# A change to a kernel

A Trainium2 kernel in raw Bass. Each change is traced through the code before it is run; then its result is given, and at the end why.

## The inputs

From the reference program:

~~~python
D_MODEL = 2048
BATCH = 1
SEQ = 256
DEPTH = 1
N_MEM = 256
MLA_HEADS = 16
QK_NOPE_DIM = 128
QK_ROPE_DIM = 64
V_HEAD_DIM = 128
KV_LORA_RANK = 512
QK_HEAD_DIM = QK_NOPE_DIM + QK_ROPE_DIM
SOFTMAX_SCALE = QK_HEAD_DIM ** -0.5
ROPE_THETA = 10000.0
Q_BLOCK = 128
LRU_WIDTH = D_MODEL
LRU_BLOCKS = 16
LRU_BLOCK_DIM = LRU_WIDTH // LRU_BLOCKS
LRU_CONV_WIDTH = 4
LRU_C = 8.0
X_HEADS = 4
X_HEAD_DIM = 128
D_FF = 5632
FFN_CONV_WIDTH = 3
EPS = 1e-6
Q_COLS = MLA_HEADS * QK_HEAD_DIM
IN_SIZES = (Q_COLS, KV_LORA_RANK, QK_ROPE_DIM, LRU_WIDTH, LRU_WIDTH, D_MODEL, D_MODEL)
IN_COLS = sum(IN_SIZES)
IN_SPLIT_IDX = tuple(int(v) for v in np.cumsum(IN_SIZES)[:-1])
kernel_name = "hybrid_mla_rglru_gated_merge_layer"
~~~

The reference program's inputs, by name, type and shape:

~~~text
x: float32 [1, 256, 2048]
mem: float32 [1, 256, 2048]
positions: int32 [1, 256]
g_pre_mix: float32 [1, 2048]
g_post_mix: float32 [1, 2048]
w_in: float32 [1, 2048, 11840]
g_ckv: float32 [1, 512]
w_ukv: float32 [1, 512, 4096]
w_o_mla: float32 [1, 2048, 2048]
w_conv_lru: float32 [1, 4, 2048]
b_conv_lru: float32 [1, 2048]
w_rg: float32 [1, 16, 128, 128]
b_rg: float32 [1, 16, 128]
w_ig: float32 [1, 16, 128, 128]
b_ig: float32 [1, 16, 128]
lru_lambda: float32 [1, 2048]
w_o_lru: float32 [1, 2048, 2048]
w_out: float32 [1, 2048, 2048]
g_pre_x: float32 [1, 2048]
g_post_x: float32 [1, 2048]
g_mem: float32 [1, 2048]
w_cq: float32 [1, 2048, 512]
w_ck: float32 [1, 2048, 512]
w_cv: float32 [1, 2048, 512]
w_co: float32 [1, 512, 2048]
g_pre_ffn: float32 [1, 2048]
g_post_ffn: float32 [1, 2048]
w_up: float32 [1, 2048, 11264]
w_fconv: float32 [1, 3, 11264]
b_fconv: float32 [1, 11264]
w_down: float32 [1, 5632, 2048]
~~~

## The kernel

This version passes the check below. Parts that the changes do not touch are left out, as marked.

~~~python
from contextlib import ExitStack
import concourse.bass as bass
from concourse import mybir
F32 = mybir.dt.float32
F32R = mybir.dt.float32r
I32 = mybir.dt.int32
ALU = mybir.AluOpType
ACT = mybir.ActivationFunctionType
AX = mybir.AxisListType.X
P = 128
D = 2048
T = 256
KT = D // P
HEADS, NOPE, ROPE = 16, 128, 64
# ... lines 15 to 22 left out
SLOTS = 4
LEAD = 2
OFF_CKV = HEADS * QH
OFF_LX = OFF_CKV + RANK + ROPE
OFF_LY = OFF_LX + D
OFF_GM = OFF_LY + D
OFF_GL = OFF_GM + D
# ... lines 30 to 38 left out
TERMS = [(0, 0), (1, 0), (0, 1)]
XSCALE = 128 ** -0.5
Q_ORDER = [1, 2, 0]
NEG = -1e30
G_PRE_MIX, G_POST_MIX, G_PRE_X, G_POST_X, G_MEM, G_PRE_FFN, G_POST_FFN, B_CONV = range(0, 128, 16)
# ... lines 44 to 54 stand in the diff
            g += max(e, 1)
            self.used.append(g)
        self.steps, self.tiles = g, sum(ends)
# ... lines 58 to 68 stand in the diff
        return i * (16 * self.n // SLOTS) + 16 * ((self.p0 + c) // SLOTS + 1)
class Tally:
    def __init__(self, eng, sem):
        self.eng, self.sem, self.n, self.off = eng, sem, 0, 0
    def mark(self, ins):
        ins.then_inc(self.sem, 1)
        self.n += 1
        return ins
    def now(self):
        return self.off + self.n
    def wait(self):
        self.eng.wait_ge(self.sem, self.now())
    def link(self, ins):
        self.mark(ins)
        self.wait()
PH_A = Phase(None, 1, [0] * 7 + [1])
# ... lines 85 to 94 stand in the diff
PH_CV = Phase(PH_CQ, 1, [0, 2, 0, 2])
PH_CO = Phase(PH_CV, 1, [0] * 4)
PH_UP, PH_DN, _last = [], [], PH_CO
for _first, _count in GROUPS:
    PH_UP.append(Phase(_last, _count // 2, [0, 2, 0, 2]))
# ... lines 100 to 102 left out
def build(nc, a, out):
    def w3(ap):
        return ap.rearrange("(k p) c -> p k c", p=P)
    w_in, w_ukv, w_om, w_ol, w_out = (w3(a[n][0]) for n in ("w_in", "w_ukv", "w_o_mla", "w_o_lru", "w_out"))
# ... lines 107 to 113 left out
    with ExitStack() as ctx:
        def sb(name, shape, dt=F32):
            return ctx.enter_context(nc.sbuf_tensor(name, shape, dt))
        def sem(name):
            return ctx.enter_context(nc.semaphore(name))
        raw = sb("raw", [P, SLOTS, 2048])
        wsp = sb("wsp", [P, SLOTS, 2, 2048], F32R)
        hsp = sb("hsp", [P, KT, 2 * T], F32R)
        asp = sb("asp", [P, KT, 2 * T], F32R)
        big_a = sb("big_a", [P, KT, T])
        big_b = sb("big_b", [P, KT, T])
        scr = sb("scr", [P, 4096])
        cr = sb("cr", [P, 4, T])
# ... lines 127 to 133 left out
        st = sb("st", [P, 96])
        nst = sb("nst", [P, 4, 20])
        ps = ctx.enter_context(nc.psum_tensor("ps", [P, 8, 512], F32))
        def s(c, n=1):
            return scr[:, c * T:(c + n) * T]
        a_tok = big_a[:, :, :].rearrange("p (m k) t -> p m (k t)", m=2)
        b_tok = big_b[:, :, :].rearrange("p (m k) t -> p m (k t)", m=2)
# ... lines 141 to 151 left out
        PT = [scr[:, 2048 + 384 * e:2048 + 384 * e + 384] for e in range(2)]
        QRAW, QROPE, ROTT = s(11), s(12), s(13)
        QN = [s(14), s(15)]
        VC = scr[:, 768:1280].rearrange("p (m e d) -> p m e d", m=2, e=2)
        KC = [cur[:, e * T:(e + 1) * T] for e in range(2)]
# ... lines 157 to 163 stand in the diff
        g_res = scr[:, 4 * T:12 * T]
        junk, junk3 = ([scr[:, n * T:(n + 2) * T] for n in at] for at in ((0, 2), (12, 14)))
# ... lines 166 to 168 left out
        UR, UC = [s(0), s(1), s(4), s(5)], [s(2), s(3), s(6), s(7)]
        HID = [s(12), s(13)]
        landed = [sem(f"landed{n}") for n in range(SLOTS)]
        hi_done, lo_done, gemm_step = sem("hi_done"), sem("lo_done"), sem("gemm_step")
        cross_done, tile_out = sem("cross_done"), sem("tile_out")
        dve_self, pool_self = sem("dve_self"), sem("pool_self")
        x_in = [sem(f"x_in{n}") for n in range(8)]
        par_in, pos_in, gate_w_in, mem_in, x2_in = (
# ... lines 177 to 181 left out
        par_turned, par_ready = sem("par_turned"), sem("par_ready")
        x_sq, x_scaled, x_turned, x_hi, x_lo = (sem(n) for n in ("x_sq", "x_scaled", "x_turned", "x_hi", "x_lo"))
        ckv_mm, ckv_sq, ckv_out, ckv_scaled, ckv_turned, ckv_hi, ckv_lo = (
            sem(n) for n in ("ckv_mm", "ckv_sq", "ckv_out", "ckv_scaled", "ckv_turned", "ckv_hi", "ckv_lo"))
        var_ready, root_ready = sem("var_ready"), sem("root_ready")
        angle_ready, table_ready = sem("angle_ready"), sem("table_ready")
        rot_done, roped = sem("rot_done"), sem("roped")
# ... lines 189 to 200 stand in the diff
        g_mix_in, wo_mm, wo_sq, wo_gain = (sem(n) for n in ("g_mix_in", "wo_mm", "wo_sq", "wo_gain"))
        x2_out, x2_sq, x2_scale, x2_turned, x2_hi, x2_lo = (
            sem(n) for n in ("x2_out", "x2_sq", "x2_scale", "x2_turned", "x2_hi", "x2_lo"))
        g_x_in, co_mm, co_sq, co_gain, diag_made = (sem(n) for n in ("g_x_in", "co_mm", "co_sq", "co_gain", "diag_made"))
        x3_turned, x3_hi, x3_lo, x3_out, x3_sq, rr_mm = (
            sem(n) for n in ("x3_turned", "x3_hi", "x3_lo", "x3_out", "x3_sq", "rr_mm"))
# ... lines 207 to 222 left out
        def quarter(b):
            return slice(b * 512, (b + 1) * 512)
# ... lines 225 to 227 left out
        def load_rows(eng, rows):
            eng.wait_ge(prow_zero, 1)
            for tile, at, name in rows:
                src = a[name]
# ... lines 232 to 235 left out
                if name == "w_conv_lru":
                    src = src[0].rearrange("k (r c) -> (k r) c", c=P)
                elif name in ("b_rg", "b_ig"):
                    src = src[0]
                else:
                    src = src[0].rearrange("(r c) -> r c", c=P)
                n = src.shape[0]
                eng.dma_start(PROW[at:at + n, tile, :], src).then_inc(par_in, 16)
        def xst(h, n):
            at = 64 + 8 * h + 2 * n
            return st[:, at:at + 2]
        def col(base, m):
# ... lines 248 to 255 left out
        def rounds(eng, ph, body, first_apart=False, last_apart=False):
            first, n = int(first_apart), ph.trips - last_apart
            if first_apart:
                body(0)
            if n - first == 1:
                body(first)
            else:
                with eng.Fori(first, n) as i:
                    body(i)
            if last_apart:
                body(ph.trips - 1)
        @block.sync
        def _(sp):
            def piece(ph, i, c, k, cols, src):
                if not isinstance(i, int) or ph.p(i, c) >= SLOTS:
                    sp.wait_ge(lo_done, ph.p(i, c) - SLOTS + 1)
                slot = (ph.p0 + c) % SLOTS
                dst = raw[:, slot, 0:k * cols].rearrange("p (k c) -> p k c", k=k)
                sp.dma_start(dst, src).then_inc(landed[slot], 16)
            def wide(ph, i, c, w, col):
                h = KT // 2
                piece(ph, i, c, h, T, w[:, (c % 2) * h:(c % 2) * h + h, bass.ds(col, T)])
            def plain(ph, w, base=0):
                def body(i):
                    for c in range(4):
                        wide(ph, i, c, w, i * 512 + base + (c // 2) * T)
                rounds(sp, ph, body)
            def q_cols(ph, unit0):
                def body(i):
                    for c in range(4):
                        piece(ph, i, c, 4, 2 * QH, w_in[:, 4 * c:4 * c + 4, bass.ds(i * (2 * QH) + unit0 * 2 * QH, 2 * QH)])
# ... lines 287 to 299 left out
            sp.dma_start(invf[:, :], a["inv_freq"]).then_inc(pos_in, 16)
# ... lines 301 to 303 left out
            def ukv(i):
                for c in range(4):
# ... lines 306 to 324 stand in the diff
            plain(PH_CK, w_ck)
            plain(PH_CQ, w_cq)
            plain(PH_CV, w_cv)
            for c in range(4):
                piece(PH_CO, 0, c, 1, D, w_co[:, c:c + 1, :])
# ... lines 330 to 340 left out
            for m in range(2):
                for b in range(4):
                    sp.wait_ge(fin_out, 4 * m + b + 1)
                    cols = slice(b * 512, (b + 1) * 512)
# ... lines 345 to 347 left out
        def _(pe):
            last_in = {}
            def enter(ph, banks):
                need = max([last_in[b] + 1 for n, b in enumerate(banks)
                            if b in last_in and last_in[b] > ph.t0 + n - len(banks)] or [0])
                if need:
                    pe.wait_ge(tile_out, need)
                for n, b in enumerate(banks):
                    last_in[b] = ph.t_end - len(banks) + n
            def claim(ph, i, j, back=4):
                if not isinstance(i, int) or ph.t(i, j) >= back:
                    pe.wait_ge(tile_out, ph.t(i, j) + 1 - back)
            def arrive(ph, i, c):
                pe.wait_ge(lo_done, ph.p(i, c) + 1)
# ... lines 362 to 387 left out
            def wide_piece(ph, i, c, src, ready=None, paced=False):
                u, h = c // 2, c % 2
                arrive(ph, i, c)
                order = [(j, k) for k in range(8) for j in range(2)] if paced else [(j, k) for j in range(2) for k in range(8)]
                for j, k in order:
                    if k == 0 and h == 0:
                        claim(ph, i, 2 * u + j)
                    if ready and j == 0:
                        ready(8 * h + k)
                    f, l = h == 0 and k == 0, h == 1 and k == 7
                    feature_tile(ph, i, c, 2 * u + j, 2 * u + j, c, lambda part, _, k=k, j=j: wtile(c, part, 8, k, j * P),
                                 8 * h + k, 1, src, f, l, l or (h == 0 and j == 1 and k == 7))
            def wide_unit(ph, i, u, src, between=None, ready=None):
                for c in (2 * u, 2 * u + 1):
# ... lines 402 to 413 stand in the diff
                    pe.matmul(ps[:, 7, 0:P], ident[:, :], ident[:, :], start=True, stop=True)
            warm(11)
            pe.wait_ge(g_in0, 16)
            pe.transpose(ps[:, 4, 0:P], GROW, ident[:, :]).then_inc(g_turned, 1)
            def turn(src_tok, k, bank, col, done):
                for m in range(2):
                    mm = pe.transpose(ps[:, bank, col + m * P:col + (m + 1) * P], src_tok[:, m, k * P:(k + 1) * P], ident[:, :])
                mm.then_inc(done, 1)
# ... lines 422 to 496 left out
            def attention(u, between):
# ... lines 498 to 531 left out
                mm.then_inc(pv_done, 1)
            pe.wait_ge(tile_out, PH_Q0.t_end)
# ... lines 534 to 550 stand in the diff
                    if c != 2:
                        return
                    pe.wait_ge(gate_w_in, i * 32 + 32)
                    for e in range(2):
                        pe.wait_ge(conv_done, i * 2 + e + 1)
                        if not isinstance(i, int) or i:
                            pe.wait_ge(gates_act, i * 4)
                        for g in range(2):
                            mm = pe.matmul(ps[:, 4 + e, g * T:(g + 1) * T], GW[:, g, e, :], XC[e], start=True, stop=True)
                        mm.then_inc(gates_mm, 1)
                wide_unit(PH_LRU, i, 0, hsp)
# ... lines 562 to 602 stand in the diff
                    if k % 4 == 0:
                        pe.wait_ge(x2_out, k // 2 + 2)
# ... lines 605 to 748 left out
        def _(act):
            load_x(act, 1)
            def root(n, out_, in_, scale=1.0):
                act.wait_ge(var_ready, n)
                act.activation(out_, in_, ACT.Sqrt, scale=scale).then_inc(root_ready, 1)
            def hi(ph, i, c):
                p0 = ph.p0 + c
                if isinstance(i, int) and ph.p(i, c) >= PIECES:
                    return
                if c >= SLOTS and c - SLOTS < ph.n:
                    act.wait_ge(gemm_step, ph.g(i, ph.used[c - SLOTS]))
                elif not isinstance(i, int) or ph.g(i, 0) > 0:
                    act.wait_ge(gemm_step, ph.g(i, 0))
                act.wait_ge(landed[p0 % SLOTS], ph.landed(i, c))
                n = piece_size(ph, c)
                act.activation(wsp[:, p0 % SLOTS, 0, 0:n], raw[:, p0 % SLOTS, 0:n], ACT.Copy).then_inc(hi_done, 1)
            def cross(ph, i, j, slot=None, bank=None, scaled=None):
                slot = j % 4 if slot is None else slot
                bank = j % 4 if bank is None else bank
                act.wait_ge(gemm_step, ph.g(i, ph.done[j]))
                if not isinstance(i, int) or ph.t(i, j) >= 3:
                    act.wait_ge(tile_out, ph.t(i, j) - 2)
# ... lines 771 to 784 stand in the diff
                for m in range(2):
                    act.wait_ge(x_in[4 * m + b], 16)
                    act.activation(b_tok[:, m, quarter(b)], a_tok[:, m, quarter(b)], ACT.Square,
                                   accum_out=nst[:, 3, 4 * m + b:4 * m + b + 1]).then_inc(x_sq, 1)
# ... lines 789 to 837 left out
            def attention(u, ph, i, between):
# ... lines 839 to 843 left out
                for e in range(2):
                    act.wait_ge(neg_max, u * 2 + e + 1)
                    for q in range(2):
                        n = 2 * e + q
                        blk = PR[e][:, P * q:P * q + P * (q + 1)]
                        act.activation(blk, blk, ACT.Exp, bias=st[:, 12 + n:13 + n],
                                       accum_out=st[:, 16 + n:17 + n]).then_inc(exps_done, 1)
# ... lines 851 to 858 left out
                act.activation(asp[:, bass.ds(u * 2, 2), 0:T], ps[:, 6, :].rearrange("p (e t) -> p e t", e=2),
                               ACT.Copy).then_inc(o_hi, 1)
            def q_tiles(i, part):
                if part:
# ... lines 863 to 891 stand in the diff
                    act.activation(YY[e], YY[e], ACT.Gelu_apprx_tanh).then_inc(y_act, 1)
            def y_hi(i):
                for e in range(2):
                    act.wait_ge(hrg, i * 2 + e + 1)
                    act.activation(asp[:, bass.ds(i * 2 + e, 1), 0:T].rearrange("p a t -> p (a t)"), YY[e],
                                   ACT.Copy).then_inc(hrg_hi, 1)
            def lru(i):
# ... lines 899 to 919 left out
                if not isinstance(i, int) or i < ph.trips - 1:
                    for g, w in enumerate((w_rg, w_ig)):
                        act.dma_start(GW[:, g, :, :], w[:, bass.ds(i * 2 + 2, 2), :]).then_inc(gate_w_in, 16)
                hi(ph, i, 5)
                for e in range(2):
# ... lines 925 to 953 stand in the diff
                    act.activation(asp[:, k, 0:T], ps[:, 4 + (k // 2) % 4, (k % 2) * T:(k % 2 + 1) * T], ACT.Copy,
                                   scale=par[:, G_MEM + k:G_MEM + k + 1]).then_inc(mem_hi, 1)
            def square(out_, in_, norm, m, b):
                return act.activation(out_, in_, ACT.Square, accum_out=nst[:, norm, 4 * m + b:4 * m + b + 1])
# ... lines 958 to 964 left out
            def root2(n, norm, ms):
                root(n, nst[:, norm, 10 + ms.start:10 + ms.stop], nst[:, norm, 8 + ms.start:8 + ms.stop])
# ... lines 967 to 977 stand in the diff
            def x2_high(ks):
                for k in ks:
                    act.wait_ge(x2_turned, k - k % 2 + 2)
                    act.activation(hsp[:, k, 0:T], ps[:, 4 + (k // 2) % 4, (k % 2) * T:(k % 2 + 1) * T], ACT.Copy,
# ... lines 982 to 1115 left out
            for m in range(2):
                for b in range(4):
                    act.wait_ge(y_out, 8 * (len(GROUPS) - 1) + 4 * m + b + 1)
                    act.activation(sq_junk[:, b * 512:(b + 1) * 512], y_tok[:, m, b * 512:(b + 1) * 512], ACT.Square,
                                   accum_out=st[:, 40 + 4 * m + b:41 + 4 * m + b]).then_inc(fin_sq, 1)
                root(9 + m, st[:, 4 + m:5 + m], st[:, 2 + m:3 + m])
        @block.vector
        def _(dve):
            own = Tally(dve, dve_self)
            def lo(ph, i, c):
                p0 = ph.p0 + c
                if isinstance(i, int) and ph.p(i, c) >= PIECES:
                    return
                dve.wait_ge(hi_done, ph.p(i, c) + 1)
                n, slot = piece_size(ph, c), p0 % SLOTS
                dve.tensor_tensor(wsp[:, slot, 1, 0:n], raw[:, slot, 0:n], wsp[:, slot, 0, 0:n].bitcast(F32),
                                  ALU.subtract).then_inc(lo_done, 1)
# ... lines 1133 to 1139 stand in the diff
            def small_rms(n, src_sem, count):
                dve.wait_ge(src_sem, count)
                dve.tensor_scalar(st[:, 2:4], st[:, 0:2], 1.0 / D, EPS, ALU.mult, ALU.add).then_inc(var_ready, 1)
                dve.wait_ge(root_ready, n)
                newton(st[:, 2:4], st[:, 4:6], st[:, 6:8], st[:, 26:28])
            def newton(v, root_, r0, r):
# ... lines 1146 to 1149 left out
                ins = dve.tensor_tensor(r, r, r0, ALU.mult)
# ... lines 1151 to 1198 left out
            for to in (0, 64):
                ins = dve.tensor_tensor(KRAW[to:to + 64, :], ps[64:P, 4, 0:T], cr[64:P, 3, :], ALU.add)
# ... lines 1201 to 1224 left out
            def rotate(n, dst, src):
# ... lines 1226 to 1228 left out
                dve.tensor_tensor(dst, dst, ROTT, ALU.add).then_inc(roped, 1)
            lo(PH_Q0, 0, 4)
            lo(PH_Q0, 0, 5)
            def q_out(ph, i):
                low, high = slice(0, 64), slice(64, P)
# ... lines 1234 to 1240 stand in the diff
                        for src, dst, to in moves[b]:
                            ins = dve.tensor_tensor(dst[to, :], ps[src, b, 0:T], cr[src, n, :], ALU.add)
                    ins.then_inc(tile_out, 1)
# ... lines 1244 to 1265 left out
            def attention(u, ph, i, between, per=0):
# ... lines 1267 to 1286 left out
                dve.tensor_tensor(asp[:, bass.ds(u * 2, 2), T:2 * T], ps[:, 6, :].rearrange("p (e t) -> p e t", e=2),
                                  asp[:, bass.ds(u * 2, 2), 0:T].bitcast(F32), ALU.subtract).then_inc(o_lo, 1)
            n0 = own.n
            dve.wait_ge(mask_made, 2)
# ... lines 1291 to 1323 stand in the diff
                own.n, own.off = n0, i * 8
                lo(ph, i, 2)
                lo(ph, i, 3)
                for e in range(2):
                    add(ph, i, e, XR[e]).then_inc(tile_out, 1)
# ... lines 1329 to 1332 left out
                for d in (1, 2, 3):
                    for e in range(2):
                        dve.wait_ge(dve_self, own.now() - 1 + (e if d == 3 else 0))
                        ins = dve.scalar_tensor_tensor(out=XC[e][:, d:T], in0=XR[e][:, 0:T - d],
# ... lines 1337 to 1358 left out
            def y_lo(i):
                for e in range(2):
                    dve.wait_ge(hrg_hi, i * 2 + e + 1)
                    m = asp[:, bass.ds(i * 2 + e, 1), :].rearrange("p a t -> p (a t)")
# ... lines 1363 to 1388 stand in the diff
                    dve.scalar_tensor_tensor(out=asp[:, k, T:2 * T], in0=ps[:, 4 + (k // 2) % 4, (k % 2) * T:(k % 2 + 1) * T],
                                             scalar=par[:, G_MEM + k:G_MEM + k + 1], in1=asp[:, k, 0:T].bitcast(F32),
                                             op0=ALU.mult, op1=ALU.subtract).then_inc(mem_lo, 1)
            def wo_gains(ns):
                for n in ns:
                    dve.wait_ge(wo_sq, n + 1)
                    m, cols = wo_cols(n)
                    dve.tensor_tensor(b_tok[:, m, cols], ps[:, n, :], g_res[:, cols], ALU.mult).then_inc(wo_gain, 1)
            def make_diag(norm, m):
                dve.tensor_scalar(diag[m], ident[:, :], nst[:, norm, 14 + m:15 + m], None, ALU.mult).then_inc(diag_made, 1)
# ... lines 1399 to 1406 stand in the diff
                    dve.wait_ge(mem_turned, KT)
                    wo_gains(range(4))
# ... lines 1409 to 1626 left out
        def _(pool):
# ... lines 1628 to 1639 left out
            def attention(u):
                if not isinstance(u, int):
                    pool.wait_ge(pv_done, u)
                pool.tensor_copy(cur[:, :].rearrange("p (e t) -> p e t", e=2), big_a[:, bass.ds(u * 2, 2), :]).then_inc(kv_cur, 1)
                pool.tensor_copy(scr[:, 768:1280].rearrange("p (m d) -> p m d", m=2), b_tok[:, :, bass.ds(u * T, T)]).then_inc(kv_cur, 1)
                for e in range(2):
                    pool.wait_ge(sums_inv, u * 2 + e + 1)
                    for q in range(2):
                        n = 2 * e + q
                        blk = PR[e][:, P * q:P * q + P * (q + 1)]
                        inv = st[:, 20 + n:21 + n].to_broadcast([P, P * (q + 1)])
                        pool.tensor_tensor(blk, blk, inv, ALU.mult).then_inc(probs_ready, 1)
# ... lines 1652 to 1655 left out
            n0 = own.n
# ... lines 1657 to 1661 left out
            def lru(i):
# ... lines 1663 to 1665 left out
                for e in range(2):
# ... lines 1667 to 1670 left out
                    own.mark(pool.tensor_tensor(SQT[e], SQT[e], RC[e], ALU.mult))
                    own.link(pool.tensor_scalar(RC[e], RC[e], 2.0, -1.0, ALU.mult, ALU.add))
                    pool.tensor_tensor(SQT[e], SQT[e], IG[e], ALU.mult).then_inc(lru_a, 1)
                assert own.n == n0 + 6
# ... lines 1675 to 1691 stand in the diff
                        done = i * 2 + f0 + e
                        pool.wait_ge(gelu_done, done + 1)
                        pool.wait_ge(up_conv, i * 4 + 2 * f0 + 2 + e + 1)
                        if not isinstance(i, int) or f0:
# ... lines 1696 to 1716 left out
~~~

## The check

Each version is built for the chip and then run in the instruction-level simulator with its race detector on. The run must end, and the outputs must be finite and agree with the reference within bounds. A version can fail by a data race, a semaphore race, a deadlock, NaN or inf, wrong values, a read of memory that it has not written, or a refusal by the build. The simulator fills memory that was never written with NaN and refuses most reads of bytes that still belong to an earlier tile. The race detector takes semaphore waits and drains, with what follows from them, as order. Queue order serves between TensorE's matmuls and transposes, except in the row-tile case below; on another engine it does not order a compute instruction's write after an earlier compute instruction's read, whatever the distance. It also counts as data races, when nothing orders them, two engines on one PSUM bank and 32-partition quadrant, reads included; two matmuls from different row tiles of one tiling mode into one bank and quadrant; and two Pool instructions in which different Q7 cores both read or both write the same 16 partitions, the cores being counted from each operand's start partition. A wait on an engine's compute instruction covers its earlier compute instructions. Most reads of SBUF or PSUM bytes last written under another tensor's name are refused, padding included.

## Change 1, to the kernel above

~~~diff
--- before.py
+++ after.py
@@ -44,11 +44,12 @@
 W_CONV, B_RG, B_IG, LAM, G_CKV = 128, 192, 208, 224, 240
 W_F, B_F = 256, 640
 class Phase:
-    def __init__(self, after, trips, ends):
+    def __init__(self, after, trips, ends, crosses=True):
         self.trips, self.ends, self.n = trips, ends, len(ends)
         self.p0 = after.p_end if after else 0
         self.t0 = after.t_end if after else 0
         self.g0 = after.g_end if after else 0
+        self.x0 = after.x_end if after else 0
         self.used, self.done, g = [], [], 0
         for e in ends:
             self.done += [g + j + 1 for j in range(e)]
@@ -58,11 +59,14 @@
         self.p_end = self.p0 + self.n * trips
         self.t_end = self.t0 + self.tiles * trips
         self.g_end = self.g0 + self.steps * trips
+        self.x_end = self.x0 + (self.tiles * trips if crosses else 0)
         assert self.n % SLOTS == 0
     def p(self, i, c):
         return i * self.n + self.p0 + c
     def t(self, i, j):
         return i * self.tiles + self.t0 + j
+    def x(self, i, j):
+        return i * self.tiles + self.x0 + j
     def g(self, i, off):
         return i * self.steps + self.g0 + off
     def landed(self, i, c):
@@ -85,10 +89,10 @@
 PH_Q0 = Phase(PH_A, 1, [0, 0, 0, 3])
 PH_UKV = Phase(PH_Q0, 2, [4] * 4)
 PH_Q = Phase(PH_UKV, HEADS // 2 - 1, [0, 0, 0, 3])
-PH_GM = Phase(PH_Q, 4, [0, 2, 0, 2])
-PH_OM = Phase(PH_GM, 4, [0, 2, 0, 2])
+PH_GM = Phase(PH_Q, 2, [0, 0, 0, 2] * 2, crosses=False)
+PH_OM = Phase(PH_GM, 2, [0, 0, 0, 2] * 2, crosses=False)
 PH_LRU = Phase(PH_OM, 8, [0, 2, 0, 2])
-PH_OL = Phase(PH_LRU, 8, [0, 2, 0, 2])
+PH_OL = Phase(PH_LRU, 4, [0, 0, 0, 2] * 2, crosses=False)
 PH_WO = Phase(PH_OL, 4, [0] * 4)
 PH_CK = Phase(PH_WO, 1, [0, 2, 0, 2])
 PH_CQ = Phase(PH_CK, 1, [0, 2, 0, 2])
@@ -157,7 +161,7 @@
         GW = cur[:, :].rearrange("p (g e j) -> p g e j", g=2, e=2)
         XR, XC, RG, IG = ([s(n), s(n + 1)] for n in (0, 2, 4, 6))
         TH, SQT, RC, YY = ([s(n), s(n + 1)] for n in (8, 10, 12, 14))
-        OL_O, OL_G = [s(0), s(1)], [s(2), s(3)]
+        OLG = [s(0, 2), s(2, 2)]
         CVT = scr[:, 0:4 * T].rearrange("p (m d) -> p m d", m=2)
         CKT = [s(12 + j) for j in range(4)]
         RR = s(11)
@@ -189,12 +193,11 @@
         scores_done, neg_max, exps_done, sums_inv, probs_ready, probs_turned, probs_copied, pv_done, o_hi, o_lo = (
             sem(n) for n in ("scores_done", "neg_max", "exps_done", "sums_inv", "probs_ready", "probs_turned",
                              "probs_copied", "pv_done", "o_hi", "o_lo"))
-        gate_done = sem("gate_done")
         conv_done, gates_mm, gates_act, lru_t, lru_root, lru_a, lru_scan, y_act, hrg, hrg_hi, hrg_lo = (
             sem(n) for n in ("conv_done", "gates_mm", "gates_act", "lru_t", "lru_root", "lru_a", "lru_scan",
                              "y_act", "hrg", "hrg_hi", "hrg_lo"))
         lru_rc = sem("lru_rc")
-        olg_sig, merged_out, m_hi, m_lo = sem("olg_sig"), sem("merged_out"), sem("m_hi"), sem("m_lo")
+        merged_out, m_turned, m_hi, m_lo = sem("merged_out"), sem("m_turned"), sem("m_hi"), sem("m_lo")
         mem_sq, mem_scaled, mem_turned, mem_hi, mem_lo = (
             sem(n) for n in ("mem_sq", "mem_scaled", "mem_turned", "mem_hi", "mem_lo"))
         rms_ready = sem("rms_ready")
@@ -306,19 +309,26 @@
                     piece(PH_UKV, i, c, RT, 512, w_ukv[:, :, bass.ds(i * 2048 + c * 512, 512)])
             rounds(sp, PH_UKV, ukv)
             q_cols(PH_Q, 1)
-            plain(PH_GM, w_in, OFF_GM)
-            plain(PH_OM, w_om)
+            def quarter_rows(ph, i, c, w, col):
+                piece(ph, i, c, 4, 512, w[:, 4 * (c % 4):4 * (c % 4) + 4, bass.ds(col, 512)])
+            def tokens(ph, w, base=0):
+                for i in range(ph.trips):
+                    for c in range(8):
+                        quarter_rows(ph, i, c, w, i * 1024 + base + (c // 4) * 512)
+            tokens(PH_GM, w_in, OFF_GM)
+            tokens(PH_OM, w_om)
             def lru(i):
                 for c in range(4):
                     wide(PH_LRU, i, c, w_in, i * T + (OFF_LX if c < 2 else OFF_LY))
             rounds(sp, PH_LRU, lru)
             def o_lru(i):
-                for c in range(4):
-                    if c < 2:
-                        wide(PH_OL, i, c, w_in, i * T + OFF_GL)
+                for c in range(8):
+                    if c < 4:
+                        quarter_rows(PH_OL, i, c, w_in, i * 512 + OFF_GL)
                     else:
-                        wide(PH_OL, i, c, w_ol, i * 2 * P)
-            rounds(sp, PH_OL, o_lru)
+                        quarter_rows(PH_OL, i, c, w_ol, i * 512)
+            for i in range(PH_OL.trips):
+                o_lru(i)
             for p in range(16):
                 k, c0 = 2 * (p % 8), (p // 8) * 1024
                 piece(PH_WO, p // 4, p % 4, 2, 1024, w_out[:, k:k + 2, c0:c0 + 1024])
@@ -402,12 +412,22 @@
                     wide_piece(ph, i, c, src, ready, paced=ready is not None)
                     if between:
                         between(c)
-            def plain(ph, src):
-                enter(ph, [0, 1, 2, 3])
-                def body(i):
-                    for u in range(2):
-                        wide_unit(ph, i, u, src)
-                rounds(pe, ph, body)
+            def rows_mm(bank, src, k, m, c, cols, first, last):
+                for t, (part, low) in enumerate(TERMS):
+                    mm = pe.matmul(ps[:, bank, :], src[:, k, low * T + m * P:low * T + (m + 1) * P], wsp[:, c, part, cols],
+                                   start=(first and t == 0), stop=(last and t == 2))
+                return mm
+            def token_piece(ph, i, c, src, banks, back=4):
+                q, j0 = c % 4, 2 * (c // 4)
+                arrive(ph, i, c)
+                for m in range(2):
+                    if q == 0:
+                        claim(ph, i, j0 + m, back)
+                    for k in range(4):
+                        mm = rows_mm(banks[j0 % 4 + m], src, 4 * q + k, m, q, slice(k * 512, (k + 1) * 512),
+                                     q == 0 and k == 0, q == 3 and k == 3)
+                    if q == 3 or m == 1:
+                        mm.then_inc(gemm_step, 1)
             pe.wait_ge(consts_made, 2)
             def warm(count):
                 for _ in range(count):
@@ -534,17 +554,20 @@
             for n, b in enumerate(Q_ORDER):
                 last_in[b] = PH_Q.t_end - 3 + n
             rounds(pe, PH_Q, lambda i: attention(i, lambda c: q_piece(PH_Q, i, c)), first_apart=True)
-            enter(PH_GM, [0, 1, 2, 3])
-            def scores_read(k):
-                if k == 7:
-                    pe.wait_ge(neg_max, HEADS)
-            attention(HEADS // 2 - 1,
-                      lambda c: wide_piece(PH_GM, 0, c, hsp, ready=scores_read if c == 2 else None))
-            with pe.Fori(1, PH_GM.trips) as i:
-                for c in range(4):
-                    wide_piece(PH_GM, i, c, hsp)
+            gm_banks = [1, 2, 0, 3]
+            attention(HEADS // 2 - 1, lambda c: token_piece(PH_GM, 0, c, hsp, gm_banks, back=3))
+            pe.wait_ge(neg_max, HEADS)
+            for c in range(4, 8):
+                token_piece(PH_GM, 0, c, hsp, gm_banks, back=3)
+            for c in range(8):
+                token_piece(PH_GM, 1, c, hsp, gm_banks)
+            for n, b in enumerate(gm_banks):
+                last_in[b] = PH_GM.t_end - 4 + n
             pe.wait_ge(o_lo, HEADS // 2)
-            plain(PH_OM, asp)
+            enter(PH_OM, [0, 1, 2, 3])
+            for i in range(PH_OM.trips):
+                for c in range(8):
+                    token_piece(PH_OM, i, c, asp, [0, 1, 2, 3])
             enter(PH_LRU, [0, 1, 2, 3])
             def lru(i):
                 def gates(c):
@@ -562,41 +585,54 @@
                 wide_unit(PH_LRU, i, 1, hsp, between=gates)
             rounds(pe, PH_LRU, lru, first_apart=True)
             enter(PH_OL, [0, 1, 2, 3])
+            def turn_merged(ks):
+                for k in ks:
+                    if k % 4 == 0:
+                        pe.wait_ge(merged_out, 2 * (k // 4) + 2)
+                    if k >= 8 and k % 2 == 0:
+                        pe.wait_ge(m_lo, k - 6)
+                    turn(a_tok, k, 4 + k // 2 % 4, (k % 2) * T, m_turned)
             def o_lru(i):
-                wide_unit(PH_OL, i, 0, hsp)
-                pe.wait_ge(hrg_lo, KT)
-                wide_unit(PH_OL, i, 1, asp)
-            rounds(pe, PH_OL, o_lru)
-            def rows_mm(bank, src, k, m, c, cols, first, last):
-                for t, (part, low) in enumerate(TERMS):
-                    mm = pe.matmul(ps[:, bank, :], src[:, k, low * T + m * P:low * T + (m + 1) * P], wsp[:, c, part, cols],
-                                   start=(first and t == 0), stop=(last and t == 2))
-                return mm
+                last = isinstance(i, int) and i == PH_OL.trips - 1
+                for c in range(8):
+                    if c == 4:
+                        pe.wait_ge(hrg_lo, KT)
+                    token_piece(PH_OL, i, c, hsp if c < 4 else asp, [0, 1, 2, 3])
+                    if last and c == 3:
+                        pe.wait_ge(gates_act, 2 * KT)
+                        turn_merged(range(8))
+                    if last and c == 5:
+                        turn_merged(range(8, 12))
+            rounds(pe, PH_OL, o_lru, first_apart=True, last_apart=True)
             def turn_mem(ks):
                 for k in ks:
+                    if k == 0:
+                        pe.wait_ge(m_lo, KT)
                     if k >= 8 and k % 2 == 0:
                         pe.wait_ge(mem_lo, k - 6)
                     turn(b_tok, k, 4 + k // 2 % 4, (k % 2) * T, mem_turned)
             for p in range(16):
                 arrive(PH_WO, p // 4, p % 4)
                 if p < 8:
-                    pe.wait_ge(m_lo, p + 1)
+                    pe.wait_ge(m_lo, 2 * p + 2)
                 if p == 8:
                     pe.wait_ge(mem_lo, KT)
-                for k in (2 * (p % 8), 2 * (p % 8) + 1):
-                    for m in range(2):
-                        if p == 0 and k == 0:
-                            pe.wait_ge(tile_out, PH_OL.t_end - 2 + 2 * m)
-                        for b in range(2):
-                            at = (k % 2) * 1024 + b * 512
-                            mm = rows_mm(4 * (p // 8) + 2 * m + b, hsp, k, m, p % 4, slice(at, at + 512), k == 0, k == KT - 1)
-                            if k == KT - 1 and (m, b) != (1, 1):
-                                mm.then_inc(wo_mm, 1)
+                pair = (2 * (p % 8), 2 * (p % 8) + 1)
+                for m, k in [(m, k) for m in range(2) for k in pair] if p == 0 else [(m, k) for k in pair for m in range(2)]:
+                    if p == 0 and k == 0:
+                        pe.wait_ge(tile_out, PH_OL.t_end - 2 + 2 * m)
+                    for b in range(2):
+                        at = (k % 2) * 1024 + b * 512
+                        mm = rows_mm(4 * (p // 8) + 2 * m + b, hsp, k, m, p % 4, slice(at, at + 512), k == 0, k == KT - 1)
+                        if k == KT - 1 and (m, b) != (1, 1):
+                            mm.then_inc(wo_mm, 1)
                 mm.then_inc(gemm_step, 1)
                 if p == 0:
+                    turn_merged(range(12, KT))
+                if p == 2:
                     pe.wait_ge(mem_scaled, 2)
                     turn_mem(range(8))
-                if p == 3:
+                if p == 5:
                     turn_mem(range(8, KT))
             def turn_x2(c):
                 for k in X2_TURNS[c]:
@@ -771,14 +807,10 @@
                 if scaled is not None:
                     act.wait_ge(up_ready, scaled)
                 act.activation(cr[:, slot, :], ps[:, bank, T:2 * T], ACT.Copy).then_inc(cross_done, 1)
-            def plain(ph):
-                def body(i):
-                    for c in range(4):
-                        hi(ph, i, c + LEAD)
-                        if c % 2:
-                            for e in range(2):
-                                cross(ph, i, c - 1 + e)
-                rounds(act, ph, body)
+            def gate(ph, i, j, bank, dst):
+                act.wait_ge(gemm_step, ph.g(i, ph.done[j]))
+                act.wait_ge(tile_out, ph.t(i, j))
+                act.activation(dst, ps[:, bank, :], ACT.Sigmoid).then_inc(tile_out, 1)
             act.wait_ge(consts_made, 1)
             act.activation(st[:, 95:96], ones[:, 0:1], ACT.Sqrt)
             for b in range(4):
@@ -863,29 +895,30 @@
                     for n, b in enumerate(Q_ORDER):
                         cross(PH_Q, i, n, slot=n, bank=b)
             rounds(act, PH_Q, lambda i: attention(i, PH_Q, i, lambda part: q_tiles(i, part)))
-            def gm_tiles(i, part):
-                for e in range(2):
-                    cross(PH_GM, i, 2 * part + e)
-                for e in range(2):
-                    act.wait_ge(tile_out, PH_GM.t(i, 2 * part + e + 1))
-                    m = big_a[:, bass.ds(i * 4 + 2 * part + e, 1), :].rearrange("p a t -> p (a t)")
-                    act.activation(m, m, ACT.Sigmoid).then_inc(gate_done, 1)
-            attention(HEADS // 2 - 1, PH_GM, 0, lambda part: gm_tiles(0, part))
+            def gm_gates(i, half):
+                for m in range(2):
+                    gate(PH_GM, i, 2 * half + m, [1, 2, 0, 3][2 * half + m], a_tok[:, m, quarter(2 * i + half)])
+            attention(HEADS // 2 - 1, PH_GM, 0, lambda part: part and gm_gates(0, 0))
             for m in range(2):
                 act.dma_start(b_tok[:, m, :], mem_tok[:, m, :]).then_inc(mem_in, 16)
             for g, w in enumerate((w_rg, w_ig)):
                 act.dma_start(GW[:, g, :, :], w[:, 0:2, :]).then_inc(gate_w_in, 16)
-            with act.Fori(1, PH_GM.trips) as i:
-                for part in range(2):
-                    hi(PH_GM, i, 2 * part + 2)
-                    hi(PH_GM, i, 2 * part + 3)
-                    gm_tiles(i, part)
-            act.wait_ge(mem_in, 32)
-            for m in range(2):
-                act.activation(scr[:, 2048:4096], b_tok[:, m, :], ACT.Square, accum_out=st[:, m:m + 1]).then_inc(mem_sq, 1)
-                act.wait_ge(mem_sq, m + 1)
-            root(3, st[:, 4:6], st[:, 2:4])
-            plain(PH_OM)
+            for c in range(4, 8):
+                hi(PH_GM, 0, c + LEAD)
+            gm_gates(0, 1)
+            for c in range(8):
+                hi(PH_GM, 1, c + LEAD)
+                if c % 4 == 3:
+                    gm_gates(1, c // 4)
+            for i in range(PH_OM.trips):
+                for c in range(8):
+                    hi(PH_OM, i, c + LEAD)
+                    if i == 0 and c < 2:
+                        act.wait_ge(mem_in, 32)
+                        act.activation(scr[:, 2048:4096], b_tok[:, c, :], ACT.Square, accum_out=st[:, c:c + 1]).then_inc(mem_sq, 1)
+                        act.wait_ge(mem_sq, c + 1)
+                    if i == 0 and c == 2:
+                        root(3, st[:, 4:6], st[:, 2:4])
             def y_gelu(i):
                 for e in range(2):
                     act.wait_ge(tile_out, PH_LRU.t(i, 0) + 3 + e)
@@ -925,29 +958,27 @@
                     cross(ph, i, 2 + e)
             rounds(act, PH_LRU, lru, first_apart=True, last_apart=True)
             y_gelu(PH_LRU.trips - 1)
-            def merged_hi(pairs):
-                for k in pairs:
-                    act.wait_ge(gemm_step, PH_OL.g(PH_OL.trips - 1, PH_OL.used[1]))
-                    act.wait_ge(merged_out, 2 * k + 2)
-                    act.activation(hsp[:, 2 * k:2 * k + 2, 0:T], big_a[:, 2 * k:2 * k + 2, :], ACT.Copy).then_inc(m_hi, 1)
+            def merged_hi(ks):
+                for k in ks:
+                    act.wait_ge(m_turned, k - k % 2 + 2)
+                    act.activation(hsp[:, k, 0:T], ps[:, 4 + k // 2 % 4, (k % 2) * T:(k % 2 + 1) * T], ACT.Copy).then_inc(m_hi, 1)
             def o_lru(i):
                 first, last = (isinstance(i, int) and i == n for n in (0, PH_OL.trips - 1))
-                for c in range(4):
+                for c in range(8):
                     hi(PH_OL, i, c + LEAD)
                     if first and c == 0:
                         y_hi(PH_LRU.trips - 1)
                         act.dma_start(g_res, a["g_post_mix"].to_broadcast([P, D])).then_inc(g_mix_in, 16)
-                    if last and c >= 2:
-                        merged_hi(range(4) if c == 2 else range(4, 7))
-                    if c % 2:
-                        for e in range(2):
-                            cross(PH_OL, i, c - 1 + e)
-                    if c == 1:
-                        for e in range(2):
-                            act.wait_ge(tile_out, PH_OL.t(i, e) + 1)
-                            act.activation(OL_G[e], OL_G[e], ACT.Sigmoid).then_inc(olg_sig, 1)
+                    if c == 3:
+                        if not first:
+                            act.wait_ge(merged_out, i * 2)
+                        for m in range(2):
+                            gate(PH_OL, i, m, m, OLG[m])
+                    if last and c == 4:
+                        merged_hi(range(8))
+                    if last and c == 6:
+                        merged_hi(range(8, 12))
             rounds(act, PH_OL, o_lru, first_apart=True, last_apart=True)
-            merged_hi([7])
             def mem_high(ks):
                 for k in ks:
                     act.wait_ge(mem_turned, k - k % 2 + 2)
@@ -967,11 +998,13 @@
             for p in range(16):
                 hi(PH_WO, p // 4, p % 4 + LEAD)
                 if p == 1:
+                    merged_hi(range(12, KT))
+                if p == 3:
                     mem_high(range(8))
+                if p == 6:
+                    mem_high(range(8, KT))
                 if p == 4:
-                    mem_high(range(8, KT))
-                if p == 5:
-                    act.wait_ge(m_lo, KT // 2)
+                    act.wait_ge(m_lo, KT)
                     act.dma_start(a_tok, x_tok).then_inc(x2_in, 16)
                 if p == 8:
                     wo_square(range(4))
@@ -1133,7 +1166,7 @@
             def add(ph, i, j, dst, slot=None, bank=None):
                 slot = j % 4 if slot is None else slot
                 bank = j % 4 if bank is None else bank
-                dve.wait_ge(cross_done, ph.t(i, j) + 1)
+                dve.wait_ge(cross_done, ph.x(i, j) + 1)
                 return dve.tensor_tensor(dst, ps[:, bank, 0:T], cr[:, slot, :], ALU.add)
             def tile_at(buf, m):
                 return buf[:, bass.ds(m, 1), :].rearrange("p a t -> p (a t)")
@@ -1234,7 +1267,7 @@
                 moves = {1: [(low, QRAW, low), (high, QN[1], low)],
                          2: [(low, QN[1], high), (high, QRAW, high)]}
                 for n, b in enumerate(Q_ORDER):
-                    dve.wait_ge(cross_done, ph.t(i, n) + 1)
+                    dve.wait_ge(cross_done, ph.x(i, n) + 1)
                     if b == 0:
                         ins = dve.tensor_tensor(QN[0], ps[:, b, 0:T], cr[:, n, :], ALU.add)
                     else:
@@ -1291,33 +1324,28 @@
             rounds(dve, PH_Q, lambda i: attention(i, PH_Q, i, lambda part: part and q_out(PH_Q, i), 8))
             assert own.n == n0 + 8
             own.n, own.off = n0 + 8 * PH_Q.trips, 0
-            def gm_tiles(i, part):
-                for e in range(2):
-                    add(PH_GM, i, 2 * part + e, tile_at(big_a, i * 4 + 2 * part + e)).then_inc(tile_out, 1)
-            attention(HEADS // 2 - 1, PH_GM, 0, lambda part: gm_tiles(0, part))
-            with dve.Fori(1, PH_GM.trips) as i:
-                for part in range(2):
-                    lo(PH_GM, i, 2 * part + 2)
-                    lo(PH_GM, i, 2 * part + 3)
-                    gm_tiles(i, part)
-            small_rms(3, mem_sq, 2)
-            for m in range(2):
-                dve.tensor_scalar(b_tok[:, m, :], b_tok[:, m, :], st[:, 26 + m:27 + m], None, ALU.mult).then_inc(mem_scaled, 1)
-            dve.wait_ge(gate_done, KT)
-            n0 = own.n
-            def om(i):
-                own.n, own.off = n0, i * 4
-                for c in range(4):
+            attention(HEADS // 2 - 1, PH_GM, 0, lambda part: None)
+            for c in range(4, 8):
+                lo(PH_GM, 0, c + LEAD)
+            for c in range(8):
+                lo(PH_GM, 1, c + LEAD)
+            def gated(i, half):
+                for m in range(2):
+                    j = 2 * half + m
+                    dve.wait_ge(gemm_step, PH_OM.g(i, PH_OM.done[j]))
+                    dve.wait_ge(tile_out, PH_OM.t(i, j))
+                    g = a_tok[:, m, quarter(2 * i + half)]
+                    dve.tensor_tensor(g, g, ps[:, j, :], ALU.mult).then_inc(tile_out, 1)
+            for i in range(PH_OM.trips):
+                for c in range(8):
                     lo(PH_OM, i, c + LEAD)
-                    if c % 2:
-                        for e in range(2):
-                            own.mark(add(PH_OM, i, c - 1 + e, cr[:, c - 1 + e, :]))
-                        for e in range(2):
-                            dve.wait_ge(dve_self, own.now() - 1 + e)
-                            g = tile_at(big_a, i * 4 + c - 1 + e)
-                            dve.tensor_tensor(g, g, cr[:, c - 1 + e, :], ALU.mult).then_inc(tile_out, 1)
-            rounds(dve, PH_OM, om)
-            own.n, own.off = n0 + 4 * PH_OM.trips, 0
+                    if i == 0 and c == 2:
+                        small_rms(3, mem_sq, 2)
+                    if i == 0 and c in (4, 5):
+                        m = c - 4
+                        dve.tensor_scalar(b_tok[:, m, :], b_tok[:, m, :], st[:, 26 + m:27 + m], None, ALU.mult).then_inc(mem_scaled, 1)
+                    if c % 4 == 3:
+                        gated(i, c // 4)
             n0 = own.n
             def lru(i):
                 ph = PH_LRU
@@ -1363,26 +1391,30 @@
                     dve.tensor_tensor(m[:, T:2 * T], YY[e], m[:, 0:T].bitcast(F32), ALU.subtract).then_inc(hrg_lo, 1)
             rounds(dve, PH_LRU, lru, first_apart=True)
             own.n, own.off = n0 + 8 * PH_LRU.trips, 0
-            def merged_lo(pairs):
-                for k in pairs:
-                    dve.wait_ge(m_hi, k + 1)
-                    dve.tensor_tensor(hsp[:, 2 * k:2 * k + 2, T:2 * T], big_a[:, 2 * k:2 * k + 2, :],
-                                      hsp[:, 2 * k:2 * k + 2, 0:T].bitcast(F32), ALU.subtract).then_inc(m_lo, 1)
+            def merged_lo(ks):
+                for k in ks:
+                    dve.wait_ge(m_hi, k - k % 2 + 2)
+                    dve.tensor_tensor(hsp[:, k, T:2 * T], ps[:, 4 + k // 2 % 4, (k % 2) * T:(k % 2 + 1) * T],
+                                      hsp[:, k, 0:T].bitcast(F32), ALU.subtract).then_inc(m_lo, 1)
             def o_lru(i):
                 first, last = (isinstance(i, int) and i == n for n in (0, PH_OL.trips - 1))
-                for c in range(4):
+                for c in range(8):
                     lo(PH_OL, i, c + LEAD)
                     if first and c == 0:
                         y_lo(PH_LRU.trips - 1)
-                    if last and c >= 2:
-                        merged_lo(range(4) if c == 2 else range(4, 7))
-                    if c % 2:
-                        if not first:
-                            dve.wait_ge(merged_out, i * 2)
-                        for e in range(2):
-                            add(PH_OL, i, c - 1 + e, (OL_G if c == 1 else OL_O)[e]).then_inc(tile_out, 1)
+                    if last and c == 4:
+                        merged_lo(range(8))
+                    if last and c == 6:
+                        merged_lo(range(8, 12))
+                for m in range(2):
+                    dve.wait_ge(gemm_step, PH_OL.g(i, PH_OL.done[2 + m]))
+                    dve.wait_ge(tile_out, PH_OL.t(i, 2 + m))
+                    dve.tensor_tensor(OLG[m], OLG[m], ps[:, 2 + m, :], ALU.mult).then_inc(tile_out, 1)
+                for m in range(2):
+                    dve.wait_ge(tile_out, PH_OL.t(i, 2 + m) + 1)
+                    g = a_tok[:, m, bass.ds(i * 512, 512)]
+                    dve.tensor_tensor(g, g, OLG[m], ALU.add).then_inc(merged_out, 1)
             rounds(dve, PH_OL, o_lru, first_apart=True, last_apart=True)
-            merged_lo([7])
             def mem_low(ks):
                 for k in ks:
                     dve.wait_ge(mem_hi, k - k % 2 + 2)
@@ -1399,8 +1431,10 @@
             for p in range(16):
                 lo(PH_WO, p // 4, p % 4 + LEAD)
                 if p == 1:
+                    merged_lo(range(12, KT))
+                if p == 3:
                     mem_low(range(8))
-                if p == 4:
+                if p == 6:
                     mem_low(range(8, KT))
                 if p == 8:
                     dve.wait_ge(g_mix_in, 16)
@@ -1675,17 +1709,6 @@
             rounds(pool, PH_LRU, lru, first_apart=True)
             y_mult(PH_LRU.trips - 1)
             own.n, own.off = n0 + 6 * PH_LRU.trips, 0
-            n1 = own.n
-            def o_lru(i):
-                own.n, own.off = n1, i * 2
-                for e in range(2):
-                    pool.wait_ge(olg_sig, i * 2 + e + 1)
-                    pool.wait_ge(tile_out, PH_OL.t(i, 2 + e) + 1)
-                    own.link(pool.tensor_tensor(OL_O[e], OL_O[e], OL_G[e], ALU.mult))
-                    g = big_a[:, bass.ds(i * 2 + e, 1), :].rearrange("p a t -> p (a t)")
-                    pool.tensor_tensor(g, g, OL_O[e], ALU.add).then_inc(merged_out, 1)
-            rounds(pool, PH_OL, o_lru)
-            own.n, own.off = n1 + 2 * PH_OL.trips, 0
             for (f0, fn), up in zip(GROUPS, PH_UP):
                 def up_round(i):
                     for e in range(2):
~~~

### Trace

1. Diff in order, facts only.
 - `Phase` gains `crosses`, `x0`, `x_end`, `x()`.
 - PH_GM and PH_OM become 2 trips of 8 pieces, PH_OL 4 trips of 8, all without crosses.
 - `OLG` replaces `OL_O`/`OL_G` on s(0..3). Semaphores `gate_done` and `olg_sig` go; `m_turned` comes.
 - SP sends 4x512 pieces. PE's `plain` goes; `token_piece` puts tokens on partitions, one bank per tile. PE transposes merged rows into banks 4-7 and reorders WO p=0.
 - ACT's `gate` writes sigmoid from PSUM to `a_tok` or `OLG` and increments `tile_out`. The mem squares move into OM, and `merged_hi` reads PSUM.
 - DVE waits on `ph.x`, has `gated`, a new OL tail and `merged_lo` from PSUM. Pool's `o_lru` goes.

2. Counts. Do steps agree with increments? For `[0,0,0,2]*2`: used = 1,2,3,5,6,7,8,10; done = 4,5,9,10; steps 10. `if q == 3 or m == 1` gives one increment for q=0,1,2 and two for q=3, so 5 per half. done[0]=4 is m=0 of q=3. Pieces stay 16, 16 and 32, so `p`, `landed` and slots hold; p0 is a multiple of 4, hence slot q is correct. Agreement.

3. Layout. SP's piece holds rows 4q..4q+3 with 512 columns each; PE uses `slice(k * 512, (k + 1) * 512)` and source row `4 * q + k`. Columns are i*1024+(c//4)*512, equal to `quarter(2 * i + half)`. The output is [128 tokens, 512] fp32, exactly one bank. Only the first matmul of a group has start, and the two groups sit in two banks. WO already uses `rows_mm` this way.

4. GM banks. Q tiles lie in 1,2,0 at t0-3..t0-1. With back=3, tile 0 (bank 1) waits t0-2, tile 1 (bank 2) t0-1, tile 2 (bank 0) t0. Each covers its own predecessor. Bank 3 is first written at piece 4, after `pe.wait_ge(neg_max, HEADS)`. Trip 1 uses back=4: tile 0 waits t0+1, the gate that read bank 1. Entering OM, `last_in` gives bank 0 = t0-2 > t0-4, so a wait of t0-1; the other banks are met by claim. The attention body itself is left out.

5. Does ACT overwrite K in big_a too early? quarter(0) covers big_a 0,1 and 8,9; trip 1, half 1 reaches 14,15. Pool's `tensor_copy(cur...)` at u=7 read 14,15. The gate waits on gemm_step of GM trip 1, issued by PE after attention 7, whose scores need that copy. The `kv_cur` wait itself is left out. No printed line contradicts the order.

6. `tile_out` now has two incrementing engines. Can a wait be met by the wrong one? Each gate first does `act.wait_ge(tile_out, ph.t(i, j))`, so all earlier increments have landed. DVE's `gated` waits OM.t(i,j), so it starts only after all 8 GM gates. In OL, round i: ACT waits t, t+1; DVE waits t+2, t+3. The next round's ACT waits `merged_out, i * 2`, behind DVE's tail. The two engines alternate strictly.

7. Cross counts. GM, OM and OL call no `cross`, and x stands still there. LRU's x0 is Q.x_end, so its first `add` waits Q.x_end+1, which the first LRU cross supplies. Before GM x equals t. Later direct waits on cross_done, if any, are in omitted lines.

8. GM/OM progress. ACT's hi(0,8) waits used[4], piece 4, whose hi and lo came in attention and whose claims are Q's tiles and gate 0. hi(1,2) waits 10 steps, all reachable. hi(1,8) waits used[4] of trip 1; its claim t0+3 is met by `gm_gates(0, 1)`. In OM, DVE stops in `small_rms` after lo(4). ACT's squares come at c=0,1 and `root(3...)` after hi(4), which needs only piece 0. No cycle.

9. Mem statistics. The squares wait `mem_in` 32, and the junk write at scr 2048.. is separated by mem_sq. DVE scales b_tok after mem_sq 2, so ACT has finished reading. The Newton result is used at c=4; its final link is in omitted lines. DVE's `own` keeps counting through the unrolled loops, and LRU's n0 is taken afterwards. Pool's removed `own.link` takes its increments with it, and its count is reset accordingly.

10. `gated`: one PSUM input, one SBUF, legal by the PSUM page of the Trainium skill (at most one PSUM tensor input). It reads sigmoid values covered by `tile_out` >= OM.t0. Bank j is left by PE before done[j], while PE's m=1 matmuls write another bank.

11. OL and OLG. In round 0 ACT overwrites s(0..3), which were XR/XC. `y_hi(PH_LRU.trips - 1)` earlier in ACT's stream waits hrg 16, the end of the LRU chain; some readers are omitted. Later rounds wait merged_out 2i. DVE multiplies in place, then waits `tile_out >= t(i,2+m)+1` before adding, so the same-engine read after write is ordered by semaphore.

12. Merged transposes. Round i fills columns 512i.., k=4i..4i+3. `merged_out 2*(k//4)+2` asks 2, 4, 6, 8, matching two increments a round. Banks 4 and 5 held LRU gates: 8 trips of 4 give 32 = `2 * KT`. Does ACT read a bank PE still writes? It waits `k - k % 2 + 2`, both halves turned. DVE waits both ACT reads of the pair. Reuse at k=8 waits m_lo 2, at k=14 m_lo 8: the same bank's previous pair.

13. hsp is overwritten by `merged_hi` while OL runs. Turns 0-7 follow piece 3, the last hsp reader, on PE; m_turned therefore covers it. Pieces 4-7 read asp.

14. Last OL round and deadlock. PE after piece 3 needs merged_out 4, past. ACT c=3 needs merged_out 6, from DVE round 2. ACT c=4: hi(6), then merged_hi(0-7); DVE follows. PE piece 5 needs lo(5), issued at DVE c=3; turns 8-11 then find m_lo and merged_out 6. Piece 7 needs lo(7) at c=5. DVE's tail follows, giving merged_out 8. WO p=0 waits OL.t_end-2 for banks 0,1 and t_end for 2,3; turns 12-15 follow. p=6 asks m_lo 14, from DVE's p==1.

15. Mem turns after p=2 wait m_lo 16, freeing all four banks. mem_high/low at p=3 need mem_turned 8; turns 8-15 come after p=5, whose lo was at DVE p==3 before `mem_low`. The second half at p=6 feeds `mem_lo` KT at PE p=8. The DMA into a_tok waits m_lo 16, which implies every transpose of a_tok finished.

16. WO p=0 now goes m then k: groups still start at k=0 and the final matmul is m=1, k=1, b=1, carrying gemm_step. p=7 and p=15 keep the old order, so wo_mm counts hold.

17. Weighing. No printed line leads to a fault. Riskiest is the merged path through banks 4-7 into hsp, closed by `act.wait_ge(m_turned, k - k % 2 + 2)` with `pe.wait_ge(m_lo, k - 6)`. Next is two-engine `tile_out`, closed by the wait inside `gate`. Residual risk sits in omitted code using cross_done or the attention banks. The forecast is that the version passes.

Verdict before the run: it passes the check (chance of passing: 83 in 100).

### Result

The version passed the check. It also gave the right result on a Trainium2 chip.

## Why change 1 passed

A near version deadlocked:

~~~text
DeadlockException: Deadlock detected!
simulate(): machine quiescent with 62 timeline(s) still parked — deadlock:
  core 0 I-10794: parked on SemWait { wait: SyncWait { sync_type: semaphore, id: 165, ant_name: Some("gates_act"), wait_mode: sem_ge_imm, wait_value: Some(2), wait_reg: None }, receive_overhead_ns: 35 }
  core 0 I-11006: parked on SemWait { wait: SyncWait { sync_type: semaphore, id: 105, ant_name: Some("lo_done"), wait_mode: sem_ge_reg, wait_value: None, wait_reg: Some("SP_tmp_334") }, receive_overhead_ns: 0 }
[cut]
~~~

From that version to this one (the hunks that bear on the fault; 3 others are left out):

~~~diff
--- before.py
+++ after.py
@@ -45,9 +45,10 @@
 W_F, B_F = 256, 640
 class Phase:
-    def __init__(self, after, trips, ends):
+    def __init__(self, after, trips, ends, crosses=True):
         self.trips, self.ends, self.n = trips, ends, len(ends)
         self.p0 = after.p_end if after else 0
         self.t0 = after.t_end if after else 0
         self.g0 = after.g_end if after else 0
+        self.x0 = after.x_end if after else 0
         self.used, self.done, g = [], [], 0
         for e in ends:
@@ -59,4 +60,5 @@
         self.t_end = self.t0 + self.tiles * trips
         self.g_end = self.g0 + self.steps * trips
+        self.x_end = self.x0 + (self.tiles * trips if crosses else 0)
         assert self.n % SLOTS == 0
     def p(self, i, c):
@@ -64,4 +66,6 @@
     def t(self, i, j):
         return i * self.tiles + self.t0 + j
+    def x(self, i, j):
+        return i * self.tiles + self.x0 + j
     def g(self, i, off):
         return i * self.steps + self.g0 + off
@@ -86,8 +90,8 @@
 PH_UKV = Phase(PH_Q0, 2, [4] * 4)
 PH_Q = Phase(PH_UKV, HEADS // 2 - 1, [0, 0, 0, 3])
-PH_GM = Phase(PH_Q, 2, [0, 0, 0, 2] * 2)
-PH_OM = Phase(PH_GM, 2, [0, 0, 0, 2] * 2)
+PH_GM = Phase(PH_Q, 2, [0, 0, 0, 2] * 2, crosses=False)
+PH_OM = Phase(PH_GM, 2, [0, 0, 0, 2] * 2, crosses=False)
 PH_LRU = Phase(PH_OM, 8, [0, 2, 0, 2])
-PH_OL = Phase(PH_LRU, 4, [0, 0, 0, 2] * 2)
+PH_OL = Phase(PH_LRU, 4, [0, 0, 0, 2] * 2, crosses=False)
 PH_WO = Phase(PH_OL, 4, [0] * 4)
 PH_CK = Phase(PH_WO, 1, [0, 2, 0, 2])
@@ -1163,5 +1167,5 @@
                 slot = j % 4 if slot is None else slot
                 bank = j % 4 if bank is None else bank
-                dve.wait_ge(cross_done, ph.t(i, j) + 1)
+                dve.wait_ge(cross_done, ph.x(i, j) + 1)
                 return dve.tensor_tensor(dst, ps[:, bank, 0:T], cr[:, slot, :], ALU.add)
             def tile_at(buf, m):
~~~

The change could most easily have broken at `cross_done`. GM, OM and OL tiles now leave PSUM through `gate`, `gated` and the OL multiplies, which increment `tile_out` but never `cross_done`. The printed phases give 1 + 3 + 32 + 21 = 57 tiles before GM, then 8 in GM and 8 in OM, so `PH_LRU.t0` is 73.

The near version waited `dve.wait_ge(cross_done, ph.t(i, j) + 1)`. Its first LRU `add` therefore asked for 74. ACT had given 57 and could add at most three: the cross of tile j=3 waits for `tile_out` 74, which only that blocked `add` supplies. So `XR` was never written, no convolution or gates followed, and the waits parked on `gates_act` 2 and on SP's `lo_done` are likely the consequence. The printed part of the message does not name the `cross_done` wait.

Here `crosses=False` holds `x_end` still, and `dve.wait_ge(cross_done, ph.x(i, j) + 1)` asks for 58, which the first LRU cross supplies. The rule is the code's own: a count waited for must count only the instructions that increment that semaphore. The unrolled SP loops leave the waited values as they were. The chip run gave the right result; no chip run of the near version is shown.

The trace in hindsight. The forecast was right. Step 7 decided it: it puts the first LRU wait at `Q.x_end` + 1, that is 58, and sees that "x stands still" over GM and OM. The recounts agree: `used` 1,2,3,5,6,7,8,10; `gates_act` 32; `m_lo` 14 at p=6. Steps 4, 5, 7, 9 and 11 lean in part on left-out lines: the attention body, `kv_cur`, further direct `cross_done` waits, the end of `newton`, and some `XR`/`XC` readers. The simulator pass settles those doubts for the checker. The chip result shows right values in that run, not that every order is protected.

To carry over. When some phases stop incrementing a semaphore whose waits are computed from a shared running tile index, recompute the first wait of the next phase that still uses it against the increments actually issued.
